# A change to a kernel

A Trainium2 kernel in raw Bass. Each change is traced through the code before it is run; then its result is given, and at the end why.

## The inputs

From the reference program:

~~~python
D_MODEL = 2048
BATCH = 1
SEQ = 256
DEPTH = 1
PLE_DIM = 256
CONV_DIM = 1024
CONV_K = 3
MLSTM_HEADS = 4
MLSTM_HEAD_DIM = 256
MLSTM_DIM = MLSTM_HEADS * MLSTM_HEAD_DIM
MLSTM_CHUNK = 128
MIX_DIM = CONV_DIM + MLSTM_DIM
IN_COLS = 3 * CONV_DIM + 4 * MLSTM_DIM + 2 * MLSTM_HEADS
PEER_HEADS = 8
PEER_N_KEYS = 128
PEER_N_EXPERTS = PEER_N_KEYS * PEER_N_KEYS
PEER_KEY_DIM = 256
PEER_HALF = PEER_KEY_DIM // 2
PEER_TOPK = 16
PEER_TOKEN_BLOCK = 128
EPS = 1e-6
kernel_name = "hybrid_conv_mlstm_peer_block"
_drawn_inputs = setup_inputs
def setup_inputs(seed: int = 0) -> dict:
    key = jax.random.key(seed)
    ks = jax.random.split(key, 17)
    nrm = jax.random.normal
    f32 = jnp.float32
    x = nrm(ks[0], (BATCH, SEQ, D_MODEL), f32)
    p = nrm(ks[1], (DEPTH, BATCH, SEQ, PLE_DIM), f32)
    norm_mix_g = 1.0 + 0.02 * nrm(ks[2], (DEPTH, D_MODEL), f32)
    w_in = nrm(ks[3], (DEPTH, D_MODEL, IN_COLS), f32) * D_MODEL ** -0.5
    conv_w = nrm(ks[4], (DEPTH, CONV_K, CONV_DIM), f32) * CONV_K ** -0.5
    gate_base = jnp.concatenate([jnp.full((DEPTH, MLSTM_HEADS), -2.0, f32),
                                 jnp.broadcast_to(jnp.linspace(3.0, 6.0, MLSTM_HEADS, dtype=f32), (DEPTH, MLSTM_HEADS))], axis=-1)
    mlstm_gate_b = gate_base + 0.1 * nrm(ks[5], (DEPTH, 2 * MLSTM_HEADS), f32)
    mlstm_norm_g = 1.0 + 0.02 * nrm(ks[6], (DEPTH, MLSTM_DIM), f32)
    w_out = nrm(ks[7], (DEPTH, MIX_DIM, D_MODEL), f32) * MIX_DIM ** -0.5
    norm_ffn_g = 1.0 + 0.02 * nrm(ks[8], (DEPTH, D_MODEL), f32)
    peer_wq = nrm(ks[9], (DEPTH, D_MODEL, PEER_HEADS * PEER_KEY_DIM), f32) * D_MODEL ** -0.5
    peer_keys = nrm(ks[10], (DEPTH, PEER_HEADS, 2, PEER_N_KEYS, PEER_HALF), f32) * PEER_HALF ** -0.5
    peer_u = nrm(ks[11], (DEPTH, PEER_N_EXPERTS, D_MODEL), f32) * D_MODEL ** -0.5
    peer_v = nrm(ks[12], (DEPTH, PEER_N_EXPERTS, D_MODEL), f32) * D_MODEL ** -0.5
    norm_ple_g = 1.0 + 0.02 * nrm(ks[13], (DEPTH, D_MODEL), f32)
    ple_w_gate = nrm(ks[14], (DEPTH, D_MODEL, D_MODEL), f32) * D_MODEL ** -0.5
    ple_w_proj = nrm(ks[15], (DEPTH, PLE_DIM, D_MODEL), f32) * PLE_DIM ** -0.5
    norm_final_g = 1.0 + 0.02 * nrm(ks[16], (D_MODEL,), f32)
    return {"x": x, "p": p, "norm_mix_g": norm_mix_g, "w_in": w_in, "conv_w": conv_w,
            "mlstm_gate_b": mlstm_gate_b, "mlstm_norm_g": mlstm_norm_g, "w_out": w_out,
            "norm_ffn_g": norm_ffn_g, "peer_wq": peer_wq, "peer_keys": peer_keys,
            "peer_u": peer_u, "peer_v": peer_v, "norm_ple_g": norm_ple_g,
            "ple_w_gate": ple_w_gate, "ple_w_proj": ple_w_proj, "norm_final_g": norm_final_g}
def setup_inputs(seed=0):
    import zlib
    import numpy as np
    out = dict(_drawn_inputs(seed))
    spreads = {}
    factors = {'mlstm_norm_g': 8.0,
     'norm_ffn_g': 8.0,
     'peer_wq': 7.313,
     'peer_keys': 7.284,
     'peer_u': 8.0,
     'peer_v': 7.266,
     'norm_ple_g': 8.0,
     'norm_final_g': 2.908}
    for name, (base, spread) in spreads.items():
        noise = np.random.default_rng([zlib.crc32(name.encode()), seed]).standard_normal(out[name].shape)
        drawn = base * np.exp(spread * noise) if base else spread * noise
        out[name] = __import__('jax').numpy.asarray(drawn.astype(out[name].dtype))
    for name, factor in factors.items():
        out[name] = (out[name] * factor).astype(out[name].dtype)
    return out
~~~

## The kernel

This version passes the check below. Parts that the changes do not touch are left out, as marked.

~~~python
from contextlib import ExitStack
import concourse.bass as bass
from concourse import mybir
F32 = mybir.dt.float32
F32R = mybir.dt.float32r
U32 = mybir.dt.uint32
ALU = mybir.AluOpType
ACT = mybir.ActivationFunctionType
AX = mybir.AxisListType
P = 128
D = 2048
S = 256
TT = S // P
KT = D // P
KQ = KT // 4
NB = 512
ROUND = 2 * NB
CONV = 1024
TAPS = 3
H, HD = 4, 256
HW = HD + 1
CT = CONV // P
PH, TOPK, NK = 8, 16, 128
CAND = TOPK * TOPK
SLOTS = PH * TOPK
PLE = 256
PT = PLE // P
EPS = 1e-6
FAR = -3.0e38
G = 4
GROUPS = SLOTS // G
RING = 4
# ... lines 33 to 39 stand in the diff
BLOCKS_OUT, BLOCKS_WQ, BLOCKS_PLE = 4, 4, 4
class Count:
    def __init__(self, engine, sem):
        self.engine, self.sem, self.n, self.steps = engine, sem, 0, 0
    def done(self, instruction):
        instruction.then_inc(self.sem, 1)
        self.n, self.steps = self.n + 1, self.steps + 1
    def wait(self):
        self.engine.wait_ge(self.sem, self.n)
# ... lines 49 to 51 left out
def build(nc, x, p, g_mix, w_in, conv_w, gate_b, g_mlstm, w_out, g_ffn, wq, keys, u_tab, v_tab,
          g_ple, w_gate, w_proj, g_final, out):
    ctx = ExitStack()
    with ctx:
        def sb(name, shape, dt=F32):
            return ctx.enter_context(nc.sbuf_tensor(name, shape, dt))
        def sem(name):
            return ctx.enter_context(nc.semaphore(name))
# ... lines 60 to 62 left out
        xn = sb("xn", [P, TT, D])
        xT_hi = sb("xT_hi", [P, KT, S], F32R)
        xT_lo = sb("xT_lo", [P, KT, S], F32R)
        pT = sb("pT", [P, PT, S])
# ... lines 67 to 75 left out
        qT = view(CT * S, "p (c t) -> p c t", t=S)
        kT = view(CT * S, "p (c t) -> p c t", t=S)
# ... lines 78 to 85 left out
        keys_raw = qT.rearrange("p c t -> p (c t)").rearrange("p (a c) -> p a c", c=P)
        p_raw = big[:, CT * S:CT * S + TT * PLE].rearrange("p (a c) -> p a c", a=TT)
# ... lines 88 to 101 stand in the diff
        scT = diag_e
        o_gain = scores1[:, TT * H:2 * TT * H, :].rearrange("p a n -> p (a n)")
        kN = tmp[:, :].rearrange("p (h d) -> p h d", h=H)
# ... lines 105 to 121 stand in the diff
        gates = sb("gates", [P, TT, 2 * H])
        abs_f = sb("abs_f", [P, TT, H])
        exp_f = sb("exp_f", [P, TT, H])
        log_f = sb("log_f", [P, TT, H])
        lf = sb("lf", [P, TT, H])
        bcum = sb("bcum", [P, TT, H])
# ... lines 128 to 131 left out
        mb = sb("mb", [P, 2 * H])
# ... lines 133 to 155 left out
        idx_now = [sb(f"idx_now{i}", [P, G], U32) for i in range(2)]
# ... lines 157 to 159 left out
        ps = [ctx.enter_context(nc.psum_tensor(f"ps{i}", [P, NB], F32)) for i in range(8)]
        x_in = [sem(f"x_in{t}") for t in range(TT)]
        small_in = [sem(f"small_in{i}") for i in range(6)]
        gain_in = [sem(f"gain_in{i}") for i in range(3)]
        final_in = sem("final_in")
        wp_in = sem("wp_in")
        raw_in = [sem(f"raw_in{i}") for i in range(RING)]
        hi_ready = sem("hi_ready")
        lo_ready = sem("lo_ready")
# ... lines 169 to 174 stand in the diff
        xT_a = sem("xT_a")
# ... lines 176 to 181 stand in the diff
        softplus = sem("softplus")
        lf_ready = sem("lf_ready")
        diag_e_ready = sem("diag_e_ready")
        mix_mm = sem("mix_mm")
# ... lines 186 to 198 left out
        yT_mm = sem("yT_mm")
        yT_a = sem("yT_a")
        yT_v = sem("yT_v")
        conv_ready = sem("conv_ready")
        conv_a = sem("conv_a")
        conv_v = sem("conv_v")
# ... lines 205 to 211 stand in the diff
        gate_exp = sem("gate_exp")
        idx_ready = sem("idx_ready")
        gate_c = sem("gate_c")
        u_in = [sem(f"u_in{i}") for i in range(G)]
        v_in = [sem(f"v_in{i}") for i in range(G)]
        u_used = sem("u_used")
# ... lines 218 to 224 stand in the diff
        ple_added = sem("ple_added")
# ... lines 226 to 228 left out
        dve_c = sem("dve_c")
# ... lines 230 to 244 stand in the diff
                sp.dma_start(raw[slot], src.rearrange("(k p) n -> p k n", p=P)
                             [:, quarter * KQ:(quarter + 1) * KQ, bass.ds(col, NB)]).then_inc(raw_in[slot], 16)
# ... lines 247 to 253 left out
            sp.wait_ge(conv_v, 2)
            sp.dma_start(g_rows, g_ffn.to_broadcast([P, D])).then_inc(gain_in[1], 16)
# ... lines 256 to 268 stand in the diff
                sp.dma_start(out[t * P:(t + 1) * P, :], xn[:, t, :]).then_inc(stored[t], 16)
            for t in range(TT):
                sp.wait_ge(stored[t], 16)
        @block.gpsimd
        def _(pool):
# ... lines 274 to 279 left out
            step.done(pool.memset(expert[:, TT * SLOTS:TT * SLOTS + G], 0))
# ... lines 281 to 291 stand in the diff
            def make_lo(n, slot):
                for part in range(HALVES):
                    buffer = (HALVES * slot + part) % SPLIT
# ... lines 295 to 325 stand in the diff
                for j in range(RING):
                    make_lo(i * RING + j, j)
        @block.tensor
        def _(pe):
# ... lines 330 to 332 left out
            pe.sem_inc(scores_out, 2)
            pe.sem_inc(sig_out, 4)
            pe.sem_inc(ple_used, 4)
# ... lines 336 to 353 stand in the diff
                for j in range(*halves):
                    wait_half(i, block0, j)
                    hi, lo = w_hi[j % SPLIT], w_lo[j % SPLIT]
                    for c in range(4):
                        out_c = ps[2 * b + c // 2][:, c % 2 * S:(c % 2 + 1) * S]
                        for k in range(KH):
                            kk = j * KH + k
                            nc.tensor.matmul(out_c, lo[:, k, c * P:(c + 1) * P], xT_hi[:, kk, :],
                                             start=(kk == 0 and c % 2 == 0), stop=False)
                            nc.tensor.matmul(out_c, hi[:, k, c * P:(c + 1) * P], xT_lo[:, kk, :],
                                             start=False, stop=False)
                            last = nc.tensor.matmul(out_c, hi[:, k, c * P:(c + 1) * P], xT_hi[:, kk, :],
                                                    start=False, stop=(kk == KT - 1 and c % 2 == 1))
                    last.then_inc(half_used, 1)
            def token_block(b, i, block0, order=ORDER_IN):
# ... lines 369 to 376 stand in the diff
                            kk = quarter * KQ + j % HALVES * KH + k
# ... lines 378 to 381 left out
                            last = nc.tensor.matmul(ps[2 * b + t][:, :], xT_hi[:, kk, t * P:(t + 1) * P], hi[:, k, :],
# ... lines 383 to 398 stand in the diff
            pe.wait_ge(small_in[4], 16)
            for t in range(TT):
                for k in range(PT):
# ... lines 402 to 407 stand in the diff
                    pe.wait_ge(setup_v, n)
# ... lines 409 to 428 stand in the diff
                    for d in range(2):
                        last = nc.tensor.matmul(
                            ps[6 + a][:, hh * P:(hh + 1) * P], qT[:, 2 * hh + d, a * P:(a + 1) * P],
# ... lines 432 to 439 stand in the diff
                    token_block(b, i * 2, 4 + b)
# ... lines 441 to 468 left out
            for hh in range(H):
                for d in range(2):
                    last = nc.tensor.matmul(ps[hh][:, 0:HW], qT[:, 2 * hh + d, P:2 * P], state[:, hh, d, :],
# ... lines 472 to 494 stand in the diff
                for t in range(TT):
# ... lines 496 to 508 left out
            pe.sem_inc(v_used, G)
            pe.wait_ge(scores_out, 6)
            for t in range(TT):
# ... lines 512 to 517 stand in the diff
                        for s in range(G):
                            pe.wait_ge(v_in[s], g * 16 + 16)
                            pe.wait_ge(diag_ready, g * G + (s + 1))
                            for n in range(4):
                                last = nc.tensor.matmul(ps[4 * t + n][:, :], v_diag[s],
# ... lines 523 to 529 stand in the diff
                    token_block(b, i * 2, PLE0 + b)
                    pe.wait_ge(ple_used, i * 4 + (2 * b + 2))
                    pe.wait_ge(wp_in, 16)
# ... lines 533 to 537 left out
                    last.then_inc(ple_mm, 1)
# ... lines 539 to 545 stand in the diff
            act.dma_start(o_gain, g_mlstm.to_broadcast([P, CONV])).then_inc(small_in[3], 16)
# ... lines 547 to 562 stand in the diff
                for part in range(HALVES):
                    act.wait_ge(half_used, n * HALVES + (part + 1))
                    nc.scalar.activation(w_hi[(HALVES * slot + part) % SPLIT][:, :, :],
                                         raw[slot][:, part * KH:(part + 1) * KH, :], ACT.Copy).then_inc(hi_ready, 1)
            def hi_quarters(first, last):
                for n in range(first, last):
                    make_hi(n // RING, n, n % RING)
            def hi_blocks(first, last):
                with act.Fori(first, last) as i:
                    for j in range(RING):
# ... lines 573 to 581 stand in the diff
            step.done(nc.scalar.activation(exp_f[:, :, :], abs_f[:, :, :], ACT.Exp, scale=-1.0))
            step.wait()
# ... lines 584 to 615 left out
            hi_blocks(9, 13)
# ... lines 617 to 636 stand in the diff
                    act.wait_ge(scores_mm, m - 1)
                act.wait_ge(half_used, through(WQ0 + m))
                for j in range(2):
                    nc.scalar.activation(q_heads[m % 2][:, 2 * j:2 * j + 2, :].rearrange("p c t -> p (c t)"),
# ... lines 641 to 652 stand in the diff
                at_m = q0 + RING * m + 2
# ... lines 654 to 669 left out
            for t in range(TT):
                if t == 0:
                    with act.Fori(0, UNITS // 2) as i:
                        for par in range(2):
                            g = i * 2 + par
                            act.wait_ge(now_used, g + 1)
                            nc.scalar.activation(scores_now[:, :, :], scores1[:, bass.ds(i * 4 + 2 * par, 2), :],
                                                 ACT.Copy).then_inc(now_ready, 1)
                            group(par, g)
                    gates_of(EARLY, UNITS)
                with act.Fori(UNITS // 2 if t == 0 else 0, GROUPS // 2) as i:
                    for par in range(2):
# ... lines 682 to 693 stand in the diff
                    act.wait_ge(ple_added, 2 * (m - 1))
# ... lines 695 to 697 left out
            hi_quarters(q0 + 2, q0 + RING + 2)
# ... lines 699 to 726 stand in the diff
                dve.wait_ge(half_used, through(n))
                for j in range(2):
                    to = dst[:, 4 * b + 2 * j:4 * b + 2 * j + 2, :].rearrange("p c t -> p (c t)")
                    if scale is None:
                        v.tensor_copy(to, ps[2 * b + j][:, :]).then_inc(free_v, 1)
                    else:
# ... lines 733 to 760 stand in the diff
            for a in range(TT):
# ... lines 762 to 772 stand in the diff
                        out=pw[:, a * H + hh, :], in0=ps[4 + a][:, hh * P:(hh + 1) * P],
# ... lines 774 to 798 left out
            for a in range(TT):
                last = v.tensor_tensor(pw[:, a * H:(a + 1) * H, :], ps[6 + a][:, :].rearrange("p (h s) -> p h s", h=H),
# ... lines 801 to 838 left out
            for a in range(TT):
                for hh in range(H):
                    last = v.scalar_tensor_tensor(
# ... lines 842 to 850 left out
            dve.wait_ge(free_v, 4 + 24)
# ... lines 852 to 857 stand in the diff
                dve.wait_ge(free_v, 4 + 2 * (n + 1))
# ... lines 859 to 869 left out
                v.tensor_tensor(conv[:, four, :], conv[:, four, :], bT[:, four, :], ALU.mult).then_inc(conv_ready, 1)
                if b == 0:
# ... lines 872 to 882 stand in the diff
            for n in range(BLOCKS_OUT):
# ... lines 884 to 949 left out
            dve.wait_ge(pool_c, 6)
# ... lines 951 to 963 stand in the diff
                for s in range(G):
                    dve.wait_ge(u_in[s], g * 16 + 16)
                    v.tensor_tensor_reduce(out=u_rows[s], in0=u_rows[s], in1=xn[:, t, :], scale=1.0,
                                           scalar=0.0, op0=ALU.mult, op1=ALU.add,
                                           accum_out=dots[par][:, s:s + 1]).then_inc(u_used, 1)
# ... lines 969 to 976 left out
            for t in range(TT):
                if t == 0:
# ... lines 979 to 993 left out
                    softmax(EARLY, UNITS)
# ... lines 995 to 1002 stand in the diff
                dve.wait_ge(sig_out, 4 + 2 * (n + 1))
# ... lines 1004 to 1031 left out
~~~

## The check

Each version is built for the chip and then run in the instruction-level simulator with its race detector on. The run must end, and the outputs must be finite and agree with the reference within bounds. A version can fail by a data race, a semaphore race, a deadlock, NaN or inf, wrong values, a read of memory that it has not written, or a refusal by the build. The simulator fills memory that was never written with NaN and refuses most reads of bytes that still belong to an earlier tile. The race detector takes semaphore waits and drains, with what follows from them, as order. Queue order serves between TensorE's matmuls and transposes, except in the row-tile case below; on another engine it does not order a compute instruction's write after an earlier compute instruction's read, whatever the distance. It also counts as data races, when nothing orders them, two engines on one PSUM bank and 32-partition quadrant, reads included; two matmuls from different row tiles of one tiling mode into one bank and quadrant; and two Pool instructions in which different Q7 cores both read or both write the same 16 partitions, the cores being counted from each operand's start partition. A wait on an engine's compute instruction covers its earlier compute instructions. Most reads of SBUF or PSUM bytes last written under another tensor's name are refused, padding included.

## Change 1, to the kernel above

~~~diff
--- before.py
+++ after.py
@@ -33,7 +33,7 @@
 KH = KQ // 2
 HALVES = 2
 SPLIT = 4
-EARLY = 6
+EARLY = 4
 UNITS = TT * PH - EARLY
 UNIT_STEPS = 29
 Q_AT, B_AT, GATES_AT = 3072, 0, 7168
@@ -88,14 +88,13 @@
         u_rows = [big[:, i * D:(i + 1) * D] for i in range(G)]
         v_rows = [big[:, (G + i) * D:(G + i + 1) * D] for i in range(G)]
         g_rows = u_rows[0]
-        fin_rows = u_rows[1]
         wp = big[:, 2 * D:2 * D + PT * D].rearrange("p (k n) -> p k n", k=PT)
         q_heads = [v_rows[0][:, i * 4 * S:(i + 1) * 4 * S].rearrange("p (c t) -> p c t", t=S)
                    for i in range(2)]
         sig = [[v_rows[0][:, (2 * b + t) * NB:(2 * b + t + 1) * NB] for t in range(TT)] for b in range(2)]
         scores0 = sb("scores0", [P, 2, 4, NK])
         scores1 = sb("scores1", [P, 2 * UNITS, NK])
-        scores_now = sb("scores_now", [P, 2, NK])
+        ple_rows = scores1[:, 0:D // NK, :].rearrange("p a n -> p (a n)")
         tmp = sb("tmp", [P, 1024])
         pw = scores0[:, :, :, :].rearrange("p a h s -> p (a h) s")
         diag_e = scores1[:, 0:TT * H, :]
@@ -105,17 +104,20 @@
         v_diag = [tmp[:, i * P:(i + 1) * P] for i in range(G)]
         below_top = tmp[:, 512:512 + UNITS * TOPK]
         ident = sb("ident", [P, P])
-        tri = sb("tri", [P, P])
-        last_row = sb("last_row", [P, P])
+        mix_consts = sb("mix_consts", [P, 2, P])
+        tri = mix_consts[:, 0, :]
+        last_row = mix_consts[:, 1, :]
+        scores_now = mix_consts
         mask = sb("mask", [P, P])
         ones = sb("ones", [P, P])
         stack = sb("stack", [TAPS * CT, P])
         cols = sb("cols", [P, TAPS, CT])
-        gw = sb("gw", [P, KT, 2 * H])
-        gw_hi = sb("gw_hi", [P, KT, 2 * H], F32R)
-        gw_lo = sb("gw_lo", [P, KT, 2 * H], F32R)
+        gw = tmp[:, 256:256 + KT * 2 * H].rearrange("p (k n) -> p k n", k=KT)
+        gw_split = sb("gw_split", [P, KT, 2, 2 * H], F32R)
+        gT = tmp[0:4 * H, 0:S]
         gb = sb("gb", [P, 2 * H])
         eps = sb("eps", [P, 1])
+        sq_part = sb("sq_part", [P, TT, 4])
         sq_sum = sb("sq_sum", [P, TT])
         root = sb("root", [P, TT])
         rstd = sb("rstd", [P, TT])
@@ -169,6 +171,8 @@
         half_used = sem("half_used")
         consts = sem("consts")
         free_v = sem("free_v")
+        sq_parts = sem("sq_parts")
+        sum_ready = sem("sum_ready")
         sq_done = sem("sq_done")
         xn_ready = sem("xn_ready")
         tr_mm = sem("tr_mm")
@@ -176,6 +180,9 @@
         xT_v = sem("xT_v")
         gw_a = sem("gw_a")
         gw_v = sem("gw_v")
+        gT_mm = sem("gT_mm")
+        gT_v = sem("gT_v")
+        gates_mm = sem("gates_mm")
         setup_mm = sem("setup_mm")
         setup_v = sem("setup_v")
         abs_ready = sem("abs_ready")
@@ -205,7 +212,6 @@
         q_out = sem("q_out")
         scores_mm = sem("scores_mm")
         scores_out = sem("scores_out")
-        scores_used = sem("scores_used")
         now_ready = sem("now_ready")
         now_used = sem("now_used")
         below_ready = sem("below_ready")
@@ -218,7 +224,6 @@
         v_used = sem("v_used")
         act_ready = sem("act_ready")
         diag_ready = sem("diag_ready")
-        peer_out = sem("peer_out")
         ple_mm = sem("ple_mm")
         sig_out = sem("sig_out")
         ple_used = sem("ple_used")
@@ -230,15 +235,18 @@
         pool_c = sem("pool_c")
         passed_v, passed_p, passed_s = sem("passed_v"), sem("passed_p"), sem("passed_s")
         OUT0, WQ0, PLE0 = 14, 18, 22
+        Y_STEPS = (0, 2, 1, 3)
         ORDER_IN, ORDER_OUT = (0, 1, 2, 3), (2, 3, 0, 1)
         def through(n):
             return SPLIT + HALVES * RING * (n + 1)
+        def tr_bank(norm, s):
+            return ps[4 * (s // 4) + s % 4] if norm == 2 else ps[4 + s % 4]
         block = ctx.enter_context(nc.Block())
         @block.sync
         def _(sp):
-            for t in range(TT):
-                sp.dma_start(h[:, t, :], x[t * P:(t + 1) * P, :]).then_inc(x_in[t], 16)
+            sp.dma_start(h[:, 0, :], x[0:P, :]).then_inc(x_in[0], 16)
             sp.dma_start(g_rows, g_mix.to_broadcast([P, D])).then_inc(gain_in[0], 16)
+            sp.dma_start(h[:, 1, :], x[P:2 * P, :]).then_inc(x_in[1], 16)
             def load(slot, n, src, quarter, col):
                 sp.wait_ge(lo_ready, n * HALVES + HALVES)
                 sp.sem_inc(passed_s, 1)
@@ -256,13 +264,13 @@
             stream(wq, 0, BLOCKS_WQ, WQ0)
             for j in range(2):
                 load(j, PLE0 * RING + j, w_gate, j, 0)
-            sp.wait_ge(u_used, G + TT * SLOTS)
-            sp.dma_start(g_rows, g_ple.to_broadcast([P, D])).then_inc(gain_in[2], 16)
-            sp.dma_start(wp, w_proj.rearrange("(k p) n -> p k n", p=P)).then_inc(wp_in, 16)
+            sp.wait_ge(now_used, UNITS + 1)
+            sp.dma_start(ple_rows, g_ple.to_broadcast([P, D])).then_inc(gain_in[2], 16)
             sp.wait_ge(v_used, G + TT * SLOTS)
             for j in range(2, RING):
                 load(j, PLE0 * RING + j, w_gate, j, 0)
-            sp.dma_start(fin_rows, g_final.to_broadcast([P, D])).then_inc(final_in, 16)
+            sp.dma_start(wp, w_proj.rearrange("(k p) n -> p k n", p=P)).then_inc(wp_in, 16)
+            sp.dma_start(g_rows, g_final.to_broadcast([P, D])).then_inc(final_in, 16)
             stream(w_gate, NB, BLOCKS_PLE - 1, PLE0 + 1)
             for t in range(TT):
                 sp.wait_ge(out_ready, t + 1)
@@ -281,11 +289,11 @@
             step.wait()
             pool.affine_select(out=ident[:, :], in_=ident[:, :], compare_op=ALU.not_equal, fill=1.0,
                                base=0, pattern=[[-1, P]], channel_multiplier=1).then_inc(consts, 1)
-            pool.affine_select(out=tri[:, :], in_=ones[:, :], compare_op=ALU.is_ge, fill=0.0,
+            pool.affine_select(out=tri, in_=ones[:, :], compare_op=ALU.is_ge, fill=0.0,
                                base=0, pattern=[[1, P]], channel_multiplier=-1).then_inc(consts, 1)
             pool.affine_select(out=mask[:, :], in_=mask[:, :], compare_op=ALU.is_ge, fill=FAR,
                                base=0, pattern=[[-1, P]], channel_multiplier=1).then_inc(consts, 1)
-            pool.affine_select(out=last_row[:, :], in_=ones[:, :], compare_op=ALU.is_ge, fill=0.0,
+            pool.affine_select(out=last_row, in_=ones[:, :], compare_op=ALU.is_ge, fill=0.0,
                                base=-(P - 1), pattern=[[0, P]], channel_multiplier=1).then_inc(consts, 1)
             pool.iota(iota16[:, :], pattern=[[1, TOPK]], base=0, channel_multiplier=0,
                       allow_small_or_imprecise_dtypes=True).then_inc(consts, 1)
@@ -295,31 +303,39 @@
                     pool.wait_ge(hi_ready, n * HALVES + (part + 1))
                     pool.tensor_tensor(w_lo[buffer][:, :, :], raw[slot][:, part * KH:(part + 1) * KH, :],
                                        w_hi[buffer][:, :, :].bitcast(F32), ALU.subtract).then_inc(lo_ready, 1)
-            with pool.Fori(0, PLE0) as i:
+            def gather_u(par):
+                for s in range(G):
+                    pool.indirect_dma_start(
+                        out=u_rows[s], out_offset=None, in_=u_tab[:, :],
+                        in_offset=bass.IndirectOffsetOnAxis(ap=idx_now[par][:, s:s + 1], axis=0),
+                    ).then_inc(u_in[s], 16)
+            def gather_v(par, g):
+                for s in range(G):
+                    pool.wait_ge(v_used, g * G + (s + 1))
+                    pool.sem_inc(passed_p, 1)
+                    pool.indirect_dma_start(
+                        out=v_rows[s], out_offset=None, in_=v_tab[:, :],
+                        in_offset=bass.IndirectOffsetOnAxis(ap=idx_now[par][:, s:s + 1], axis=0),
+                    ).then_inc(v_in[s], 16)
+            def gather(par, g):
+                pool.wait_ge(idx_ready, g + 1)
+                pool.wait_ge(u_used, g * G + G)
+                pool.sem_inc(passed_p, 1)
+                gather_u(par)
+                gather_v(par, g)
+            with pool.Fori(0, PLE0 - 1) as i:
                 for j in range(RING):
                     make_lo(i * RING + j, j)
-            for j in range(2):
-                make_lo(PLE0 * RING + j, j)
+            pool.wait_ge(idx_ready, 1)
+            gather_u(0)
+            for j in range(RING + 2):
+                make_lo((PLE0 - 1) * RING + j, j % RING)
             pool.wait_ge(lo_ready, HALVES * RING * (PLE0 + 1))
-            for t in range(TT):
-                with pool.Fori(0, GROUPS // 2) as i:
-                    for par in range(2):
-                        g = i * 2 + (t * GROUPS + par)
-                        pool.wait_ge(idx_ready, g + 1)
-                        pool.wait_ge(u_used, g * G + G)
-                        pool.sem_inc(passed_p, 1)
-                        for s in range(G):
-                            pool.indirect_dma_start(
-                                out=u_rows[s], out_offset=None, in_=u_tab[:, :],
-                                in_offset=bass.IndirectOffsetOnAxis(ap=idx_now[par][:, s:s + 1], axis=0),
-                            ).then_inc(u_in[s], 16)
-                        for s in range(G):
-                            pool.wait_ge(v_used, g * G + (s + 1))
-                            pool.sem_inc(passed_p, 1)
-                            pool.indirect_dma_start(
-                                out=v_rows[s], out_offset=None, in_=v_tab[:, :],
-                                in_offset=bass.IndirectOffsetOnAxis(ap=idx_now[par][:, s:s + 1], axis=0),
-                            ).then_inc(v_in[s], 16)
+            gather_v(0, 0)
+            gather(1, 1)
+            with pool.Fori(1, TT * GROUPS // 2) as i:
+                for par in range(2):
+                    gather(par, i * 2 + par)
             for j in range(2, RING):
                 make_lo(PLE0 * RING + j, j)
             with pool.Fori(PLE0 + 1, PLE0 + BLOCKS_PLE) as i:
@@ -336,18 +352,17 @@
             pe.sem_inc(u_used, G)
             pe.sem_inc(now_used, 1)
             pe.wait_ge(consts, 5)
-            def transpose_norm(norm):
-                for s in range(8):
-                    t, q = s // 4, s % 4
-                    if q == 0:
-                        pe.wait_ge(xn_ready, norm * TT + t + 1)
-                    if s >= 4:
-                        pe.wait_ge(xT_v, norm * 8 + s - 3)
-                    for j in range(4):
-                        last = nc.tensor.transpose(ps[4 + q][:, j * P:(j + 1) * P],
-                                                   xn[:, t, (4 * q + j) * P:(4 * q + j + 1) * P], ident[:, :])
-                    last.then_inc(tr_mm, 1)
-                pe.wait_ge(xT_v, norm * 8 + 8)
+            def transpose_norm(norm, tiles=(0, 1)):
+                for t in tiles:
+                    pe.wait_ge(xn_ready, norm * TT + t + 1)
+                    for q in range(4):
+                        s = 4 * t + q
+                        if t and norm != 2:
+                            pe.wait_ge(xT_v, norm * 8 + s - 3)
+                        for j in range(4):
+                            last = nc.tensor.transpose(tr_bank(norm, s)[:, j * P:(j + 1) * P],
+                                                       xn[:, t, (4 * q + j) * P:(4 * q + j + 1) * P], ident[:, :])
+                        last.then_inc(tr_mm, 1)
             def wait_half(i, block0, half):
                 pe.wait_ge(lo_ready, i * (HALVES * RING) + (HALVES * RING * (block0 + 1) + half + 1))
             def channel_block(b, i, block0, halves=(0, HALVES * RING)):
@@ -369,8 +384,11 @@
                 for j in range(HALVES * RING):
                     quarter = order[j // HALVES]
                     wait_half(i, block0, j)
-                    if order == ORDER_OUT and quarter == 0 and j % HALVES == 0:
-                        pe.wait_ge(conv_v, 2)
+                    if order == ORDER_OUT and j % HALVES == 0:
+                        if quarter >= 2:
+                            pe.wait_ge(yT_v, 2 * (quarter - 1))
+                        else:
+                            pe.wait_ge(conv_v, quarter + 1)
                     hi, lo = w_hi[j % SPLIT], w_lo[j % SPLIT]
                     for t in range(TT):
                         for k in range(KH):
@@ -383,16 +401,13 @@
                                                     start=False, stop=(j == HALVES * RING - 1 and k == KH - 1))
                     last.then_inc(half_used, 1)
             transpose_norm(0)
+            pe.wait_ge(xT_v, 8)
             pe.wait_ge(gw_v, 1)
-            for t in range(TT):
-                for k in range(KT):
-                    gates_t = ps[4][:, t * 8:(t + 1) * 8]
-                    nc.tensor.matmul(gates_t, xT_lo[:, k, t * P:(t + 1) * P], gw_hi[:, k, :],
-                                     start=(k == 0 and t == 0), stop=False)
-                    nc.tensor.matmul(gates_t, xT_hi[:, k, t * P:(t + 1) * P], gw_lo[:, k, :], start=False, stop=False)
-                    last = nc.tensor.matmul(gates_t, xT_hi[:, k, t * P:(t + 1) * P], gw_hi[:, k, :],
-                                            start=False, stop=(k == KT - 1 and t == 1))
-            last.then_inc(setup_mm, 1)
+            for k in range(KT):
+                both = gw_split[:, k, :, :].rearrange("p z n -> p (z n)")
+                nc.tensor.matmul(ps[4][0:4 * H, 0:S], both, xT_lo[:, k, :], start=(k == 0), stop=False)
+                last = nc.tensor.matmul(ps[4][0:4 * H, 0:S], both, xT_hi[:, k, :], start=False, stop=(k == KT - 1))
+            last.then_inc(gT_mm, 1)
             pe.wait_ge(small_in[2], 16)
             rows = TAPS * CT
             nc.tensor.transpose(ps[5][:, 0:rows], stack[:, :], ident[0:rows, 0:rows]).then_inc(setup_mm, 1)
@@ -402,6 +417,11 @@
                     last = nc.tensor.transpose(ps[6][:, k * S + t * P:k * S + (t + 1) * P],
                                                p_raw[:, t, k * P:(k + 1) * P], ident[:, :])
             last.then_inc(setup_mm, 1)
+            pe.wait_ge(gT_v, 1)
+            for t in range(TT):
+                last = nc.tensor.transpose(ps[4][:, S + t * 4 * H:S + (t + 1) * 4 * H], gT[:, t * P:(t + 1) * P],
+                                           ident[0:4 * H, 0:4 * H])
+            last.then_inc(gates_mm, 1)
             pe.wait_ge(small_in[5], 16)
             for n, bank in enumerate((7, 5, 6, 7)):
                 if n:
@@ -409,20 +429,14 @@
                 for j in range(4):
                     last = nc.tensor.transpose(ps[bank][:, j * P:(j + 1) * P], keys_raw[:, 4 * n + j, :], ident[:, :])
                 last.then_inc(setup_mm, 1)
-            pe.wait_ge(lf_ready, 1)
-            nc.tensor.matmul(ps[4][:, 256:264], tri[:, :], lf[:, :, :].rearrange("p a h -> p (a h)"),
-                             start=True, stop=True).then_inc(setup_mm, 1)
             with pe.Fori(0, 2) as i:
                 for b in range(2):
                     pe.wait_ge(free_v, i * 4 + (2 * b + 2))
                     channel_block(b, i * 2, b)
-            pe.wait_ge(diag_e_ready, 1)
+            pe.wait_ge(lf_ready, 1)
             pe.wait_ge(setup_v, 6)
-            for a in range(TT):
-                last = nc.tensor.matmul(ps[4 + a][:, :], ones[:, :],
-                                        diag_e[:, a * H:(a + 1) * H, :].rearrange("p h s -> p (h s)"),
-                                        start=True, stop=True)
-            last.then_inc(mix_mm, 1)
+            nc.tensor.matmul(ps[4][:, 384:392], tri, lf[:, :, :].rearrange("p a h -> p (a h)"),
+                             start=True, stop=True).then_inc(setup_mm, 1)
             pe.wait_ge(free_v, 4 + 8)
             for a in range(TT):
                 for hh in range(H):
@@ -432,8 +446,14 @@
                             kT[:, 2 * hh + d, a * P:(a + 1) * P], start=(hh == 0 and d == 0),
                             stop=(hh == H - 1 and d == 1))
             last.then_inc(mix_mm, 1)
+            pe.wait_ge(diag_e_ready, 1)
+            for a in range(TT):
+                last = nc.tensor.matmul(ps[4 + a][:, :], ones[:, :],
+                                        diag_e[:, a * H:(a + 1) * H, :].rearrange("p h s -> p (h s)"),
+                                        start=True, stop=True)
+            last.then_inc(mix_mm, 1)
             pe.wait_ge(mb_ready, 1)
-            nc.tensor.matmul(ps[4][:, 0:2 * H], last_row[:, :], mb[:, :], start=True, stop=True).then_inc(mix_mm, 1)
+            nc.tensor.matmul(ps[4][:, 0:2 * H], last_row, mb[:, :], start=True, stop=True).then_inc(mix_mm, 1)
             with pe.Fori(0, 2) as i:
                 for b in range(2):
                     pe.wait_ge(free_v, i * 4 + (2 * b + 10))
@@ -472,23 +492,26 @@
                                             start=(d == 0), stop=(d == 1))
                 last.then_inc(bank_mm, 1)
             pe.wait_ge(bank_v, 8)
-            with pe.Fori(0, 3) as i:
-                for b in range(2):
-                    pe.wait_ge(free_v, i * 4 + (2 * b + 18))
-                    channel_block(b, i * 2, 8 + b)
+            def rounds(first, last):
+                with pe.Fori(first, last) as i:
+                    for b in range(2):
+                        pe.wait_ge(free_v, i * 4 + (2 * b + 18))
+                        channel_block(b, i * 2, 8 + b)
+            rounds(0, 2)
             pe.wait_ge(y_ready, 1)
-            for s in range(4):
+            for s in Y_STEPS:
                 for j in range(4):
                     c = s % 2 * 4 + j
                     last = nc.tensor.transpose(ps[4 + s][:, j * P:(j + 1) * P],
                                                o_sig[:, s // 2, c * P:(c + 1) * P], ident[:, :])
                 last.then_inc(yT_mm, 1)
-            pe.wait_ge(yT_v, 4)
+            rounds(2, 3)
             with pe.Fori(0, 2) as i:
                 for b in range(2):
                     pe.wait_ge(free_v, i * 4 + (2 * b + 30))
                     token_block(b, i * 2, OUT0 + b, ORDER_OUT)
             transpose_norm(1)
+            pe.wait_ge(xT_v, 2 * 8)
             def scores(b, i):
                 pe.wait_ge(q_out, i * 4 + (2 * b + 2))
                 pe.wait_ge(scores_out, i * 2 + (b + 1))
@@ -512,6 +535,8 @@
                 for n in range(4):
                     nc.tensor.matmul(ps[4 * t + n][:, :], ident[:, :], h[:, t, n * NB:(n + 1) * NB],
                                      start=True, stop=True)
+                if t == 1:
+                    transpose_norm(2, (0,))
                 with pe.Fori(0, GROUPS // 2) as i:
                     for par in range(2):
                         g = i * 2 + (t * GROUPS + par)
@@ -523,7 +548,9 @@
                                                         v_rows[s][:, n * NB:(n + 1) * NB],
                                                         start=False, stop=True, skip_group_check=True)
                             last.then_inc(v_used, 1)
-            transpose_norm(2)
+                if t == 1:
+                    transpose_norm(2, (1,))
+            pe.wait_ge(xT_v, 3 * 8)
             with pe.Fori(0, 2) as i:
                 for b in range(2):
                     pe.wait_ge(sig_out, i * 4 + (2 * b + 2))
@@ -539,7 +566,7 @@
         @block.scalar
         def _(act):
             step = Count(act, act_c)
-            act.dma_start(gw[:, :, :], w_in[:, GATES_AT:GATES_AT + 2 * H].rearrange("(k p) n -> p k n", p=P))\
+            act.dma_start(gw, w_in[:, GATES_AT:GATES_AT + 2 * H].rearrange("(k p) n -> p k n", p=P))\
                 .then_inc(small_in[0], 16)
             act.dma_start(gb[:, :], gate_b.to_broadcast([P, 2 * H])).then_inc(small_in[1], 16)
             act.dma_start(stack[:, :], conv_w.rearrange("j (c p) -> (j c) p", p=P)).then_inc(small_in[2], 16)
@@ -547,16 +574,25 @@
             act.dma_start(p_raw, p.rearrange("(a t) c -> t a c", t=P)).then_inc(small_in[4], 16)
             act.dma_start(keys_raw, keys.rearrange("a n c -> n a c")).then_inc(small_in[5], 16)
             act.wait_ge(pool_c, 6)
-            def mean_square(t):
+            def square(t):
                 step.done(nc.scalar.activation(xn[:, t, :], h[:, t, :], ACT.Square, accum_out=sq_sum[:, t:t + 1]))
                 step.wait()
+            def square_part(t, n, src):
+                nc.scalar.activation(xn[:, t, n * NB:(n + 1) * NB], src, ACT.Square,
+                                     accum_out=sq_part[:, t, n:n + 1]).then_inc(sq_parts, 1)
+            def square_blocks(n):
+                for t in range(TT):
+                    square_part(t, n, h[:, t, n * NB:(n + 1) * NB])
+            def mean_root(t, norm):
+                if norm:
+                    act.wait_ge(sum_ready, (norm - 1) * TT + t + 1)
                 nc.scalar.activation(root[:, t:t + 1], sq_sum[:, t:t + 1], ACT.Sqrt, bias=eps[:, :],
                                      scale=1.0 / D).then_inc(sq_done, 1)
-            def transposes_hi(norm):
-                for s in range(8):
+            def transposes_hi(norm, steps=range(8)):
+                for s in steps:
                     act.wait_ge(tr_mm, norm * 8 + s + 1)
                     nc.scalar.activation(xT_hi[:, s % 4 * 4:s % 4 * 4 + 4, s // 4 * P:(s // 4 + 1) * P],
-                                         ps[4 + s % 4][:, :].rearrange("p (k t) -> p k t", k=4), ACT.Copy)\
+                                         tr_bank(norm, s)[:, :].rearrange("p (k t) -> p k t", k=4), ACT.Copy)\
                         .then_inc(xT_a, 1)
             def make_hi(turn, n, slot):
                 act.wait_ge(raw_in[slot], turn * 16 + 16)
@@ -573,9 +609,10 @@
                         make_hi(i, i * RING + j, j)
             for t in range(TT):
                 act.wait_ge(x_in[t], 16)
-                mean_square(t)
+                square(t)
+                mean_root(t, 0)
             act.wait_ge(small_in[0], 16)
-            nc.scalar.activation(gw_hi[:, :, :], gw[:, :, :], ACT.Copy).then_inc(gw_a, 1)
+            nc.scalar.activation(gw_split[:, :, 0, :], gw, ACT.Copy).then_inc(gw_a, 1)
             transposes_hi(0)
             hi_quarters(0, 2)
             act.wait_ge(abs_ready, 1)
@@ -617,20 +654,23 @@
             hi_quarters(13 * RING, 14 * RING)
             act.wait_ge(conv_ready, 1)
             nc.scalar.activation(xT_hi[:, 0:4, :], conv[:, 0:4, :], ACT.Copy).then_inc(conv_a, 1)
-            hi_quarters(14 * RING, 14 * RING + 2)
-            for s in range(4):
-                act.wait_ge(yT_mm, s + 1)
+            hi_quarters(OUT0 * RING, OUT0 * RING + 1)
+            act.wait_ge(half_used, through(OUT0 - 1))
+            for n, s in enumerate(Y_STEPS):
+                act.wait_ge(yT_mm, n + 1)
                 c = CT + s % 2 * 4
                 nc.scalar.activation(xT_hi[:, c:c + 4, s // 2 * P:(s // 2 + 1) * P],
                                      ps[4 + s][:, :].rearrange("p (k t) -> p k t", k=4), ACT.Copy).then_inc(yT_a, 1)
+            hi_quarters(OUT0 * RING + 1, OUT0 * RING + 2)
             act.wait_ge(conv_ready, 2)
             nc.scalar.activation(xT_hi[:, 4:8, :], conv[:, 4:8, :], ACT.Copy).then_inc(conv_a, 1)
-            hi_quarters(14 * RING + 2, 15 * RING)
-            hi_blocks(15, 18)
-            hi_quarters(WQ0 * RING, WQ0 * RING + 2)
-            act.wait_ge(free_v, 4 + 36)
+            for n in range(BLOCKS_OUT):
+                at_n = (OUT0 + n) * RING + 2
+                hi_quarters(at_n, at_n + RING)
+                act.wait_ge(free_v, 4 + 2 * (OUT0 + n + 1))
+                square_blocks(n)
             for t in range(TT):
-                mean_square(t)
+                mean_root(t, 1)
             transposes_hi(1)
             def queries(m):
                 if m >= 2:
@@ -641,12 +681,9 @@
                                          ps[2 * (m % 2) + j][:, :], ACT.Copy).then_inc(q_out, 1)
             def scores(m):
                 act.wait_ge(scores_mm, m + 1)
-                if m == 2:
-                    act.wait_ge(scores_used, 1)
-                late = m == BLOCKS_WQ - 1
-                nc.scalar.activation((scores1[:, 0:4, :] if late else scores0[:, m % 2, :, :])
+                nc.scalar.activation((scores1[:, 4 * m - 8:4 * m - 4, :] if m >= 2 else scores0[:, m, :, :])
                                      .rearrange("p c n -> p (c n)"), ps[4 + 2 * (m % 2)][:, :], ACT.Copy)
-                nc.scalar.activation(scores1[:, 4 * m + 4:4 * m + 8, :].rearrange("p c n -> p (c n)"),
+                nc.scalar.activation(scores1[:, 4 * m + 8:4 * m + 12, :].rearrange("p c n -> p (c n)"),
                                      ps[5 + 2 * (m % 2)][:, :], ACT.Copy).then_inc(scores_out, 1)
             q0 = WQ0 * RING
             for m in (0, 2):
@@ -682,12 +719,9 @@
                         group(par, i * 2 + (t * GROUPS + par))
                 act.wait_ge(v_used, G + (t + 1) * SLOTS)
                 for n in range(4):
-                    nc.scalar.activation(h[:, t, n * NB:(n + 1) * NB], ps[4 * t + n][:, :], ACT.Copy)\
-                        .then_inc(peer_out, 1)
-            act.wait_ge(peer_out, 4 * TT)
-            for t in range(TT):
-                mean_square(t)
-            transposes_hi(2)
+                    square_part(t, n, ps[4 * t + n][:, :])
+                mean_root(t, 2)
+                transposes_hi(2, range(4 * t, 4 * t + 4))
             def last_gate(m):
                 act.wait_ge(half_used, through(PLE0 + m))
                 if m >= 2:
@@ -699,28 +733,38 @@
             for m in range(BLOCKS_PLE):
                 last_gate(m)
                 hi_quarters(q0 + RING * (m + 1) + 2, min(q0 + RING * (m + 2) + 2, q0 + RING * BLOCKS_PLE))
-            act.wait_ge(ple_added, 2 * BLOCKS_PLE)
+                act.wait_ge(ple_added, 2 * (m + 1))
+                square_blocks(m)
             for t in range(TT):
-                mean_square(t)
+                mean_root(t, 3)
         @block.vector
         def _(dve):
             step = Count(dve, dve_c)
             v = nc.vector
-            def normalise(norm):
-                for t in range(TT):
+            def normalise(norm, tiles=(0, 1)):
+                if norm:
+                    for t in tiles:
+                        if norm == 2:
+                            dve.wait_ge(sq_parts, 2 * TT * 2 + 4 * (t + 1))
+                        else:
+                            dve.wait_ge(sq_parts, (norm - 1) * TT * 4 + 6 + t + 1)
+                        v.tensor_reduce(sq_sum[:, t:t + 1], sq_part[:, t, :], axis=AX.X, op=ALU.add)\
+                            .then_inc(sum_ready, 1)
+                gain = ple_rows if norm == 2 else g_rows
+                for t in tiles:
                     dve.wait_ge(sq_done, norm * TT + t + 1)
                     step.done(v.reciprocal(rstd[:, t:t + 1], root[:, t:t + 1]))
                     step.wait()
                     if t == 0:
                         dve.wait_ge(final_in if norm == 3 else gain_in[norm], 16)
                     v.scalar_tensor_tensor(out=xn[:, t, :], in0=h[:, t, :], scalar=rstd[:, t:t + 1],
-                                           in1=fin_rows if norm == 3 else g_rows, op0=ALU.mult, op1=ALU.mult)\
+                                           in1=gain, op0=ALU.mult, op1=ALU.mult)\
                         .then_inc(out_ready if norm == 3 else xn_ready, 1)
-            def transposes_lo(norm):
-                for s in range(8):
+            def transposes_lo(norm, steps=range(8)):
+                for s in steps:
                     dve.wait_ge(xT_a, norm * 8 + s + 1)
                     to = slice(s % 4 * 4, s % 4 * 4 + 4), slice(s // 4 * P, (s // 4 + 1) * P)
-                    v.tensor_tensor(xT_lo[:, to[0], to[1]], ps[4 + s % 4][:, :].rearrange("p (k t) -> p k t", k=4),
+                    v.tensor_tensor(xT_lo[:, to[0], to[1]], tr_bank(norm, s)[:, :].rearrange("p (k t) -> p k t", k=4),
                                     xT_hi[:, to[0], to[1]].bitcast(F32), ALU.subtract).then_inc(xT_v, 1)
             def empty_channels(dst, n, scale=None):
                 b = n % 2
@@ -733,28 +777,38 @@
                         v.tensor_scalar(to, ps[2 * b + j][:, :], scale, None, ALU.mult).then_inc(free_v, 1)
             normalise(0)
             dve.wait_ge(gw_a, 1)
-            v.tensor_tensor(gw_lo[:, :, :], gw[:, :, :], gw_hi[:, :, :].bitcast(F32), ALU.subtract).then_inc(gw_v, 1)
+            v.tensor_tensor(gw_split[:, :, 1, :], gw, gw_split[:, :, 0, :].bitcast(F32), ALU.subtract)\
+                .then_inc(gw_v, 1)
             transposes_lo(0)
+            dve.wait_ge(gT_mm, 1)
+            v.tensor_copy(gT, ps[4][0:4 * H, 0:S]).then_inc(gT_v, 1)
+            dve.wait_ge(setup_mm, 1)
+            v.tensor_copy(cols[:, :, :].rearrange("p j c -> p (j c)"), ps[5][:, 0:TAPS * CT]).then_inc(setup_v, 1)
+            dve.wait_ge(setup_mm, 2)
+            v.tensor_copy(pT[:, :, :].rearrange("p k t -> p (k t)"), ps[6][:, :]).then_inc(setup_v, 1)
             dve.wait_ge(small_in[1], 16)
-            dve.wait_ge(setup_mm, 1)
-            step.done(v.tensor_tensor(gates[:, :, :], ps[4][:, 0:16].rearrange("p (a n) -> p a n", a=TT),
+            dve.wait_ge(gates_mm, 1)
+            g_parts = ps[4][:, S:S + TT * 4 * H].rearrange("p (a z n) -> p a z n", a=TT, z=2)
+            step.done(v.tensor_tensor(gates[:, :, :], g_parts[:, :, 0, :],
                                       gb[:, :].unsqueeze(1).to_broadcast([P, TT, 2 * H]), ALU.add))
+            step.wait()
+            step.done(v.tensor_tensor(gates[:, :, :], g_parts[:, :, 1, :], gates[:, :, :], ALU.add))
             step.wait()
             v.scalar_tensor_tensor(out=abs_f[:, :, :], in0=gates[:, :, H:2 * H], scalar=-1.0, in1=gates[:, :, H:2 * H],
                                    op0=ALU.mult, op1=ALU.max).then_inc(abs_ready, 1)
-            dve.wait_ge(setup_mm, 2)
-            v.tensor_copy(cols[:, :, :].rearrange("p j c -> p (j c)"), ps[5][:, 0:TAPS * CT]).then_inc(setup_v, 1)
-            dve.wait_ge(setup_mm, 3)
-            v.tensor_copy(pT[:, :, :].rearrange("p k t -> p (k t)"), ps[6][:, :]).then_inc(setup_v, 1)
             for n, bank in enumerate((7, 5, 6, 7)):
-                dve.wait_ge(setup_mm, 4 + n)
+                dve.wait_ge(setup_mm, 3 + n)
                 v.tensor_copy(keysT[:, 4 * n:4 * n + 4, :].rearrange("p a n -> p (a n)"), ps[bank][:, :])\
                     .then_inc(setup_v, 1)
             dve.wait_ge(softplus, 1)
             v.scalar_tensor_tensor(out=lf[:, :, :], in0=gates[:, :, H:2 * H], scalar=0.0, in1=log_f[:, :, :],
                                    op0=ALU.min, op1=ALU.subtract).then_inc(lf_ready, 1)
-            dve.wait_ge(setup_mm, 8)
-            step.done(v.tensor_copy(bcum[:, :, :].rearrange("p a h -> p (a h)"), ps[4][:, 256:264]))
+            for n in range(2):
+                empty_channels(qT, n)
+            for n in range(2, 4):
+                empty_channels(kT, n, scale=HD ** -0.5)
+            dve.wait_ge(setup_mm, 7)
+            step.done(v.tensor_copy(bcum[:, :, :].rearrange("p a h -> p (a h)"), ps[4][:, 384:392]))
             step.wait()
             step.done(v.tensor_tensor(e_in[:, :, :], gates[:, :, 0:H], bcum[:, :, :], ALU.subtract))
             step.wait()
@@ -762,11 +816,7 @@
                 for hh in range(H):
                     last = v.tensor_scalar(diag_e[:, a * H + hh, :], ident[:, :], e_in[:, a, hh:hh + 1], None, ALU.mult)
             last.then_inc(diag_e_ready, 1)
-            for n in range(2):
-                empty_channels(qT, n)
-            for n in range(2, 4):
-                empty_channels(kT, n, scale=HD ** -0.5)
-            dve.wait_ge(mix_mm, 1)
+            dve.wait_ge(mix_mm, 2)
             for a in range(TT):
                 for hh in range(H):
                     step.done(v.scalar_tensor_tensor(
@@ -852,6 +902,12 @@
             for n in range(12, 14):
                 b = n % 2
                 dve.wait_ge(half_used, through(n))
+                if b == 1:
+                    for m, s in enumerate(Y_STEPS):
+                        dve.wait_ge(yT_a, m + 1)
+                        c, to = CT + s % 2 * 4, slice(s // 2 * P, (s // 2 + 1) * P)
+                        v.tensor_tensor(xT_lo[:, c:c + 4, to], ps[4 + s][:, :].rearrange("p (k t) -> p k t", k=4),
+                                        xT_hi[:, c:c + 4, to].bitcast(F32), ALU.subtract).then_inc(yT_v, 1)
                 for j in range(2):
                     zz = zT[:, 4 * b + 2 * j:4 * b + 2 * j + 2, :].rearrange("p c t -> p (c t)")
                     v.tensor_tensor(zz, ps[2 * b + j][:, :], zz, ALU.mult).then_inc(free_v, 1)
@@ -872,11 +928,6 @@
                     dve.wait_ge(conv_a, 1)
                     v.tensor_tensor(xT_lo[:, four, :], conv[:, four, :], xT_hi[:, four, :].bitcast(F32),
                                     ALU.subtract).then_inc(conv_v, 1)
-            for s in range(4):
-                dve.wait_ge(yT_a, s + 1)
-                c, to = CT + s % 2 * 4, slice(s // 2 * P, (s // 2 + 1) * P)
-                v.tensor_tensor(xT_lo[:, c:c + 4, to], ps[4 + s][:, :].rearrange("p (k t) -> p k t", k=4),
-                                xT_hi[:, c:c + 4, to].bitcast(F32), ALU.subtract).then_inc(yT_v, 1)
             dve.wait_ge(conv_a, 2)
             v.tensor_tensor(xT_lo[:, 4:8, :], conv[:, 4:8, :], xT_hi[:, 4:8, :].bitcast(F32), ALU.subtract)\
                 .then_inc(conv_v, 1)
@@ -951,13 +1002,12 @@
             for m in range(EARLY // 2):
                 dve.wait_ge(scores_out, 2 + (m + 1))
                 dve.sem_inc(passed_v, 1)
-                top_experts(2, lambda a, e: scores0[:, m % 2, 2 * a + e, :],
+                top_experts(2, lambda a, e: scores0[:, m, 2 * a + e, :],
                             tmp[:, 0:2 * CAND].rearrange("p (h c) -> p h c", h=2),
                             tmp[:, 2 * CAND:4 * CAND].rearrange("p (h k a) -> p h k a", h=2, k=TOPK),
                             2 * m * TOPK)
                 if m == 0:
                     v.tensor_copy(idx_now[0][:, :], expert[:, 0:G]).then_inc(idx_ready, 1)
-                dve.sem_inc(scores_used, 1)
             softmax(0, EARLY)
             def group(t, par, g):
                 v.tensor_copy(gate_now[par][:, :], gate[:, bass.ds(g * G, G)]).then_inc(gate_c, 1)
@@ -995,8 +1045,12 @@
                 with dve.Fori(UNITS // 2 if t == 0 else 0, GROUPS // 2) as i:
                     for par in range(2):
                         group(t, par, i * 2 + (t * GROUPS + par))
-            normalise(2)
-            transposes_lo(2)
+                dve.wait_ge(v_used, G + (t + 1) * SLOTS)
+                for n in range(4):
+                    step.done(v.tensor_copy(h[:, t, n * NB:(n + 1) * NB], ps[4 * t + n][:, :]))
+                step.wait()
+                normalise(2, (t,))
+                transposes_lo(2, range(4 * t, 4 * t + 4))
             for n in range(BLOCKS_PLE):
                 b = n % 2
                 dve.wait_ge(ple_mm, n + 1)
~~~

### Trace

1. The hunks in order.
- `EARLY` 6→4, so `UNITS` 10→12 and `scores1` grows to `[P, 24, NK]`.
- `fin_rows` and the `scores_now` tensor go. `ple_rows` aliases `scores1[:, 0:16]`, and `scores_now` aliases `mix_consts` (`tri`, `last_row`).
- `gw` and `gT` become views of `tmp`. `gw_split` and `sq_part` are new.
- New semaphores: `sq_parts`, `sum_ready`, `gT_mm`, `gT_v`, `gates_mm`. `scores_used` and `peer_out` go.
- `Y_STEPS` and `tr_bank` are new; norm 2 uses `ps[0..3]` for tile 0 and `ps[4..7]` for tile 1.
- SP: loads reordered; `ple_rows` loads after `now_used`; `wp` and `g_rows` load after `v_used`.
- Pool: `gather_u(0)` moves ahead of the last `make_lo` calls.
- PE: `transpose_norm` per tile, new `yT_v`/`conv_v` waits, gates computed transposed in `ps[4]`, mixer matmuls reordered, `rounds` split, norm-2 transposes inside the PEER loop.
- ACT: `square_part`, `mean_root`, yT copies moved, new score slots, `square_part` on `ps[4*t+n]` in place of the copy to `h`.
- DVE: `normalise` per tile, gate sums, yT low parts moved, and the copy `ps[4*t+n]`→`h`.

2. Transposed gates. `gT = tmp[0:16, 0:256]` and `gw = tmp[:, 256:384]` have disjoint columns. The matmul output `ps[4][0:16, 0:256]` is fp32 in one bank, with `start=(k == 0)`. PE waits `xT_v` 8 first, so the norm-0 readers of `ps[4]` are done. DVE reads after `gT_mm`, PE transposes into columns 256:288 after `gT_v`, and DVE reads them after `gates_mm`. Each `tensor_tensor` takes one PSUM input. Bank 4 changes hands by semaphore each time.

3. `setup_mm` now counts stack 1, pT 2, keys 3..6, `tri` matmul 7. DVE waits 1, 2, `3 + n` (3..6) and 7, which match. The `tri` matmul waits `lf_ready`, which DVE raises after both `g_parts` reads, so its write to `ps[4][:, 384:392]` is ordered.

4. `mix_mm`: QK into `ps[6+a]` gives 1, the ones-matmul into `ps[4+a]` gives 2, `last_row` gives 3. DVE waits 2 before reading `ps[4 + a]`. The ones-matmul waits `diag_e_ready`, raised after the `bcum` copy out of `ps[4]`. DVE empties qT and kT (`free_v` 4+8) before waiting `setup_mm` 7, and PE issues that matmul before `wait_ge(free_v, 4 + 8)`, so no cycle forms.

5. yT move. PE transposes after `rounds(0, 2)` (blocks 8..11). ACT waits `half_used` `through(13)` = 4+8·14 = 116 before overwriting `xT_hi[:, 8:16]`, so block 13 has finished reading it. DVE at n=13 waits the same count, then `yT_a` m+1, which orders its bank read after ACT's. In `Y_STEPS` (0,2,1,3), the first two fill k-tiles 8..11 for both token tiles and the last two fill 12..15. PE waits `yT_v` 2 for quarter 2 and 4 for quarter 3, and `conv_v` 1 and 2 for quarters 0 and 1. `hi_quarters(56, 57)` needs `half_used` 113 and 114, reached inside block 13. These counts agree.

6. `sq_parts`, norm 1. `square_blocks(n)` adds 2 per block, to a total of 8; (t=0, n=3) is 7 and (t=1, n=3) is 8. DVE waits 0+6+t+1 = 7, 8. `free_v` 4+2·(14+n+1) runs 34..40, and 40 equals the old `4 + 36`. Norm 3 waits 2·2·4+6+t+1 = 23, 24, which fits totals of 8 (norm 1), 8 (norm 2) and 8. `sum_ready` waits are 1, 2, then 3, 4, then 5, 6, one reduce each.

7. `sq_parts`, norm 2. ACT issues four parts per tile, reaching 12 after t=0 and 16 after t=1. DVE waits `2 * TT * 2 + 4 * (t + 1)` = 12, 16, so the counts are right. That wait sits inside `normalise(2, (t,))`, after DVE's copies.

8. Are the end-of-tile PSUM reads ordered between ACT and DVE? ACT runs `act.wait_ge(v_used, G + (t + 1) * SLOTS)` and then `square_part(t, n, ps[4 * t + n][:, :])`. DVE runs `dve.wait_ge(v_used, G + (t + 1) * SLOTS)` and then `v.tensor_copy(h[:, t, n * NB:(n + 1) * NB], ps[4 * t + n][:, :])`. For t=0 both wait for 4+128 = 132 and both read `ps[0]`..`ps[3]` on all 128 partitions. For t=1 both wait for 260 and read `ps[4]`..`ps[7]`.
DVE's waits before the copies are `v_used`, raised by PE, and the group waits. Those can cover only ACT instructions issued before `square_part`, since ACT's last `group` precedes its `v_used` wait. ACT cannot know of the copies either: they raise only `dve_c`, and ACT's next wait, `sum_ready` 3, comes after the four `square_part` calls. Before the change ACT alone read these banks.
The Trainium skill, "PSUM — Partial Sum Buffer", states that two engines on one bank and quadrant collide, a ScalarE read against a VectorE read included, and the check counts that pair as a data race. Nothing orders the two reads, on any schedule.

9. A second point at the same place: `square_part(0, n, …)` writes `xn[:, 0, …]`, which DVE's `tensor_tensor_reduce` reads as `in1`. `v_used` 132 follows `diag_ready` for the last group, and the chain from there back to `u_used` runs through ACT and DVE group lines that are left out. This step stays open.

10. `transpose_norm(2, (0,))` writes `ps[0..3]` after `xn_ready` 5. DVE raises that after its copies (`step.wait()`) and after `sq_parts` 12, so both readers are done. PE reaches it before the t=1 groups, and DVE's `normalise(2, (0,))` needs only t=0 work plus `gain_in[2]`. That load follows `now_used` 13 = 1+12 units, with two earlier `load` calls whose `lo_ready` counts Pool supplies before its gathers. No cycle shows.

11. Score slots. Tile 0 uses `scores0[:, 0]` and `scores0[:, 1]`, then `scores1[0:4]` and `[4:8]` for m=2, 3. Tile 1 uses `scores1[8:12]` up to `[20:24]`, inside 24. No `scores0` slot is reused, so `scores_used` has no remaining job. ACT's copies read index i·4+2·par up to 22:24 for i=5. `ple_rows` is overwritten only after all 12 units are consumed. `scores_now` overwrites `tri` and `last_row` under the name `mix_consts`, long after PE's mixer reads.

12. Early `gather_u(0)` writes `u_rows[0..3]`, including `g_rows`, after `idx_ready` 1. DVE raises that after `normalise(1)` has read `g_rows`, and a wait covers earlier DVE instructions. `q_heads` lie in `v_rows[0]`, untouched until `gather_v(0, 0)`. Its `v_used` seed from PE comes after the score matmuls. `wp` and the final `g_rows` load follow `v_used` 260, later than the old `u_used` wait, with the link to the last `u_rows` read in omitted lines.

13. Space per partition: `scores1` +2048 B, `scores_now` −1024 B, `gw` −512 B, `gw_split` equal to `gw_hi`+`gw_lo`, `sq_part` +32 B, a net +544 B. The total cannot be formed. Semaphores rise by three net.

14. Weighing. The printed operands are legal, and the counts in steps 2 to 7 and 10 to 12 agree. Step 8 is a fault on every schedule: ACT and DVE read `ps[0]`..`ps[3]` after the same `v_used` 132 with no semaphore between them. A refusal for space would come earlier but nothing printed shows it, and step 9 would be the same kind of fault. The forecast is a data race on the PSUM banks at the end of PEER tile 0.

Verdict before the run: it fails with a data race (chance of passing: 4 in 100).

### Result

The version failed with a data race.

~~~text
PsumBankConflict: PSUM bank conflict (core 0): Activation READ(ps0) and the earlier DVE READ(ps0) both use PSUM bank 0, partitions 0-31, and nothing orders them: the earlier instruction is DVE instruction #1059 and engine Activation is only synchronized with DVE instructions through #1058.
Prior Instruction I-5558 : DVE TensorCopy wait:S[v_used]>=132 out=[dt.float32@h_set:[[4096, 128], [1, 512]]] in=[dt.float32@ps0_set:[[512, 128], [1, 512]]]  update:S[dve_c]++1
Current Instruction I-4530 : ACT Activation wait:S[v_used]>=132 out=[dt.float32@xn_set:[[4096, 128], [1, 512]], dt.float32@sq_part_set:[[8, 128], [1, 1]]] in=[dt.float32@ps0_set:[[512, 128], [1, 512]], 0, 1, 0] func=ActivationFunctionType.Square  update:S[sq_parts]++1
~~~

## Trying a fix

Step 8 found this: I-5558 (DVE TensorCopy `ps0`→`h`) and I-4530 (ACT Square of `ps0`) both wait only for `v_used` 132. Coverage through #1058 stops just before copy #1059. DVE must wait for ACT's four `sq_parts` before copying, in both tiles.

~~~diff
--- before.py
+++ after.py
@@ -1047,4 +1047,5 @@
                         group(t, par, i * 2 + (t * GROUPS + par))
                 dve.wait_ge(v_used, G + (t + 1) * SLOTS)
+                dve.wait_ge(sq_parts, 2 * TT * 2 + 4 * (t + 1))
                 for n in range(4):
                     step.done(v.tensor_copy(h[:, t, n * NB:(n + 1) * NB], ps[4 * t + n][:, :]))
~~~

Waiting for `sq_parts` 12 and 16 places all four ACT reads before the DVE copies in each tile. ACT needs nothing from those copies before it raises the counts, so no cycle forms. Coverage through #1058 also orders the earlier DVE reads of `xn`, which settles step 9 for tile 0. No memory or semaphore is added. The remaining risk is a fault at the end of PEER tile 1, in the gate phase or in the final norm, which the first run never reached. Chance of passing: 85 in 100.

The patched version passed the check.

The run confirms the added wait in both tiles, and the PLE and final stages ran through; it tested nothing on a chip. The patch cures the fault: each tile's four ACT reads now end before DVE's first copy. It gives up overlap between reads and copies of different banks, which a count per bank would keep. The same wait inside `normalise(2, (t,))` is now redundant.

## Why change 1 failed

The deciding rule is in the Trainium skill, "PSUM — Partial Sum Buffer": two engines must not use one bank and 32-partition quadrant at once, reads against reads included. Before the change ACT alone copied the PEER sums out of these banks.

A chip would meet the fault too (not run): by that page, overlapping ScalarE and VectorE reads raise `PSUM_COLLISION` and mostly return wrong data, and here both engines wait for the same count only, so their reads may overlap.

The trace in hindsight. Step 8 decided it, and its account of the two reads holds against the message.

One clause of step 10 is false: it has Pool supply the `lo_ready` counts of the two earlier `load` calls before its gathers. Those calls wait for 178 and 180, while Pool's loop ahead of `gather_u(0)` ends at 8 + 168 = 176, so the counts come after that gather. The line that gives the starting 8 is left out; it is inferred from `wait_half`, whose first wait is for 9. The step's conclusion stands, since the patched version keeps these lines and ran to the end.

Steps 9 and 12 rested on left-out lines, and step 13 could not form the space total. The first run settles space: the build accepted the kernel and the run reached the end of PEER tile 0. Its message also settles step 9's doubt for tile 0, because the `tensor_tensor_reduce` reads of `xn[:, 0, …]` come before the first copy and ACT was synchronized up to that point. The pass of the patched version shows no race on `xn` in either tile, and none on the `u_rows` that step 12 left to omitted lines.

To carry over. When a change lets a second engine use a PSUM bank and 32-partition quadrant, even only to read and even in other columns, check that semaphores, directly or through another engine, order the one access before the other, or let the second engine read an SBUF copy once it is written. A shared wait on the producer's semaphore does not order the two readers against each other.
